# A change to a kernel

A Trainium2 kernel in Tile. Each change is traced through the code before it is run; then its result is given, and at the end why.

## The inputs

From the reference program:

~~~python
D_MODEL = 1024
BATCH = 1
SEQ = 256
DEPTH = 1
D_CONV = D_MODEL // 2
D_POOL = D_MODEL // 2
D_SC = D_MODEL // 2
CONV_A_K = 31
SC_K = 3
POOL_WINDOWS = (2, 4, 8, 16)
N_POOL_GROUPS = len(POOL_WINDOWS)
POOL_GROUP_DIM = D_POOL // N_POOL_GROUPS
POOL_OUT_DIM = D_MODEL // N_POOL_GROUPS
MAX_WINDOW = max(POOL_WINDOWS)
N_BRANCH = 3
PROJ_SPLITS = (D_CONV, 2 * D_CONV, 2 * D_CONV + D_POOL, 2 * D_CONV + D_POOL + D_SC,
               2 * D_CONV + D_POOL + 2 * D_SC, 2 * D_CONV + D_POOL + 3 * D_SC)
D_IN_PROJ = 2 * D_CONV + D_POOL + 3 * D_SC + N_BRANCH * D_MODEL
N_MEM = 256
XATTN_HEADS = 4
XATTN_HEAD_DIM = D_MODEL // XATTN_HEADS
MOE_GROUPS = 4
EXPERTS_PER_GROUP = 4
N_EXPERTS = MOE_GROUPS * EXPERTS_PER_GROUP
EXPERT_TOP_K = 2
D_EXPERT = D_MODEL // 4
EPS = 1e-6
GRID_W = 64
ATT_HEADS = 8
ATT_KV_HEADS = 2
ATT_HEAD_DIM = 64
ATT_Q_DIM = ATT_HEADS * ATT_HEAD_DIM
ATT_KV_DIM = ATT_KV_HEADS * ATT_HEAD_DIM
ATT_BLOCK = 128
ROPE_THETA = 10000.0
X_HEADS = 4
def setup_inputs(seed=0):
    out = dict(first_inputs(seed))
    for name, value in second_inputs(seed + 1).items():
        if name != "x":
            out[name + "_2"] = value
    return out
def setup_inputs(seed=0):
    import zlib
    import numpy as np
    out = dict(_drawn_inputs(seed))
    spreads = {}
    factors = {'pool_scale': 3.448,
     'norm_x_g': 8.0,
     'norm_mem_g': 3.503,
     'b_rg': 28.109,
     'b_re': 22.265,
     'q_norm_g_2': 8.0,
     'k_norm_g_2': 6.54,
     'conv_b_2': 3.912,
     'hg_lb_2': 2.778,
     'hg_out_norm_g_2': 3.006}
    for name, (base, spread) in spreads.items():
        noise = np.random.default_rng([zlib.crc32(name.encode()), seed]).standard_normal(out[name].shape)
        drawn = base * np.exp(spread * noise) if base else spread * noise
        out[name] = jnp.asarray(drawn.astype(out[name].dtype))
    for name, factor in factors.items():
        out[name] = (out[name] * factor).astype(out[name].dtype)
    return out
~~~

## The kernel

This version passes the check below. Parts that the changes do not touch are left out, as marked.

~~~python
import copy
from contextlib import ExitStack, contextmanager
import numpy as np
import concourse.bacc as bacc
import concourse.bass as bass
import concourse.tile as tile
from concourse import mybir
from concourse.bass_utils import run_bass_kernel_spmd
F32 = mybir.dt.float32
F32R = mybir.dt.float32r
U8 = mybir.dt.uint8
AF = mybir.ActivationFunctionType
# ... lines 13 to 15 left out
P = 128
T = 256
D = 1024
EPS = 1e-6
PE = ("pe", None)
LEVELS = (1, 2, 4, 8, 16, 32, 64)
def _blk(*starts):
    return np.concatenate([np.arange(s, s + P) for s in starts])
def _aq_rows():
    return np.concatenate([np.arange(h * 64, h * 64 + 64) for b in range(4) for h in (b, b + 4)])
def weight_plan():
    plan = []
# ... lines 28 to 35 stand in the diff
    lin("w_xkv", quads(0, 1), 8)
    lin("w_in", [_blk(0, 128, 512, 640), _blk(256, 384, 768, 896)], 8)
    lin("w_in", [_blk(2560, 2688, 1536, 1664), _blk(2816, 2944, 1792, 1920)], 8)
    lin("w_in", quads(2048, 1), 8)
    lin("w_in", quads(3072 + 2048, 2), 8)
# ... lines 41 to 48 stand in the diff
    lin("w_xq", quads(0, 2), 8)
    lin("w_xkv", quads(1536, 1), 8)
# ... lines 51 to 67 stand in the diff
    lin("w_out_2", quads(0, 2), 8, rows=np.concatenate([aq, np.arange(512, 1024)]))
    lin("w_xkv_2", quads(1024, 1), 8)
    lin("w_xq_2", quads(0, 2), 8)
    lin("w_xkv_2", quads(1536, 1), 8)
    lin("w_xo_2", quads(0, 2), 8)
    def up(i):
        lin("w_up_2", [_blk(i * P, (i + 1) * P, 2816 + i * P, 2816 + (i + 1) * P)], 8)
    up(0)
# ... lines 76 to 82 stand in the diff
        ("pool_scale", 8), ("conv_c_w", 12), ("norm_x_g", 8), ("norm_mem_g", 8), ("norm_ffn_g", 8),
        ("norm_f_g", 8), ("pre_mix_g_2", 8), ("q_norm_g_2", 1), ("k_norm_g_2", 1), ("hg_lb_2", 16),
        ("hg_out_norm_g_2", 1), ("post_mix_g_2", 8), ("pre_x_g_2", 8), ("mem_norm_g_2", 8),
        ("post_x_g_2", 8), ("pre_ffn_g_2", 8), ("conv_w_2", 132), ("conv_b_2", 44), ("post_ffn_g_2", 8)]
VOFF = {}
# ... lines 88 to 94 left out
        self.hi, self.lo, self.nk = hi, lo, nk
# ... lines 96 to 100 left out
class Task:
    def __init__(self, gen, prio, ready):
        self.gen, self.prio, self.ready = gen, prio, ready
        self.pe, self.on, self.done, self.busy = False, None, False, False
    def at(self):
        t = 0.0 if self.on is None else self.on()
        return None if t is None or self.busy else max(self.ready, t)
def size(ap):
    n = 1
    for s in ap.shape[1:]:
# ... lines 111 to 116 stand in the diff
    @staticmethod
    def span(ap):
        row = ap.ap[0][0]
        lo = ap.offset % row
        return ap.tensor.name, lo, lo + sum(s * (n - 1) for s, n in ap.ap[1:]) + 1
    def when(self, reads, writes=(), eng=None):
        t = 0.0
        for aps, every in ((reads, False), (writes, True)):
# ... lines 125 to 134 stand in the diff
        for ap in writes:
            name, lo, hi = self.span(ap)
            l = [e for e in self.log.get(name, ()) if not (lo <= e[0] and e[1] <= hi)]
            l.append([lo, hi, end, True, eng])
            self.log[name] = l
        for ap in reads:
            name, lo, hi = self.span(ap)
            l = self.log.setdefault(name, [])
            for e in l:
                if not e[3] and e[4] == eng and e[0] == lo and e[1] == hi:
                    e[2] = max(e[2], end)
# ... lines 146 to 152 stand in the diff
    def born(self, name, t):
        self.log[name] = [[0, 1 << 30, t, False, None]]
class Engine:
    BASE = (AF.Copy, AF.Identity, AF.Square)
    def __init__(self, clock, eng, key):
        self.clock, self.eng, self.key = clock, eng, key
    def __getattr__(self, name):
        fn = getattr(self.eng, name)
        def call(out, *args, **kw):
            c = self.clock
            reads = [x for x in list(args) + [v for k, v in kw.items() if k != "accum_out"] if isinstance(x, bass.AP)]
            writes = [out] + [kw[k] for k in ("accum_out",) if k in kw]
            n = max([size(out)] + [size(x) for x in reads])
            if self.key == "dve":
                cost = 0.069 + n / 960.0 * (6.7 if name == "reciprocal" else 1.0)
                if name in ("scalar_tensor_tensor", "tensor_scalar") and any(size(x) == 1 for x in reads) and n > 1:
                    cost += 0.06
            else:
                cost = 0.093 + n / 1200.0
                f = next((x for x in args if isinstance(x, AF)), AF.Copy)
                if f not in self.BASE and f != c.func:
                    cost += 1.28
                    c.func = f
            c.issue(self.key, cost, reads, writes)
            return fn(out, *args, **kw)
# ... lines 178 to 184 stand in the diff
        self.ctx, self.tc, self.nc, self.a = ctx, tc, tc.nc, aps
        self.dbg = dbg or {}
        self.c = Clock()
        self.V = Engine(self.c, tc.nc.vector, "dve")
        self.S = Engine(self.c, tc.nc.scalar, "act")
        self.rings = {}
        pool = lambda name, bufs, **kw: ctx.enter_context(tc.tile_pool(name=name, bufs=bufs, **kw))
        self.cpool = pool("const", 1)
        self.stg = pool("stg", self.STG)
# ... lines 194 to 197 left out
        self.pm = pool("pm", 4, space=PSUM)
# ... lines 199 to 214 stand in the diff
        self.uid += 1
        return f"{s}{self.uid}"
    def tile(self, pool, shape, dt, tag, bufs):
        t = pool.tile(shape, dt, tag=tag, name=self.name(tag), bufs=bufs)
        name, ring = t.tensor.name, self.rings.setdefault((id(pool), tag), [])
        if len(ring) >= bufs:
            old = min(ring, key=self.c.used)
            self.c.born(name, self.c.used(old))
            ring.remove(old)
        ring.append(name)
        return t
# ... lines 226 to 234 left out
    def v4(self, dt=F32):
        return self.t4(dt).rearrange("p (a t) -> p a t", a=4)
# ... lines 237 to 244 left out
    def t2(self, tag="t2", bufs=2, pool=None):
        return self.tile(pool or self.sml, [P, 2, T], F32, tag, bufs)
    def col(self, w, tag="col", bufs=8):
        return self.tile(self.sml, [P, 16 if tag == "col" else 8], F32, tag, bufs)[:, :w]
    def row(self, tag, bufs=1, pool=None):
        return self.tile(pool or self.sml, [P, T], F32, tag, bufs)
    def vec(self, name, i, n=1):
        o, _ = VOFF[name]
        return self.vecs[:, o + i:o + i + n]
# ... lines 254 to 266 left out
        t.busy, self.c.last = True, 0.0
# ... lines 268 to 275 left out
    def runnable(self, t, late=False):
        at = t.at()
# ... lines 278 to 282 left out
    def wait(*ts):
        yield None, lambda: max(t.ready for t in ts) if all(t.done for t in ts) else None
    def splits(self, urgent):
        c, f = self.c, self.c.free
# ... lines 287 to 296 stand in the diff
                due = self.now + sum(self.cost(x) for x in range(self.used, n))
                if at > max(f[eng], self.now) + 0.4 or start + 1.2 + self.MARGIN < due - (1.2 if eng == "act" else 0.0):
                    continue
            elif at > max(f[eng], self.now) + 0.2 or f[eng] > self.now + self.AHEAD:
# ... lines 301 to 304 left out
    def split_weight(self, eng, n, src):
        w = src.shape[1]
        if eng == "act":
            hi = self.tile(self.wsp, [P, 1024], F32R, "whi", self.HI)[:, :w]
            self.S.copy(hi, src)
            self.whi[n] = hi
            self.n_hi += 1
        else:
            lo = self.tile(self.wsp, [P, 1024], F32R, "wlo", self.LO)[:, :w]
# ... lines 314 to 334 stand in the diff
        self.c.issue("dma", size(out) * P * 4 / 348e3, [], [out], lag=2.0)
# ... lines 336 to 349 left out
    def need(self, t, until=None):
        while t is not None and not t.done and not (until and until()):
# ... lines 352 to 354 left out
            at = [x.at() - (0 if x.pe else self.AHEAD) for x in self.tasks if x.at() is not None]
            at = [x for x in at if x > self.now]
            if at:
                f["pe"] = min(at)
            else:
                x = next((x for x in [t] + self.tasks if x.at() is not None), None)
                if x is not None:
                    self.step(x)
                else:
# ... lines 364 to 371 stand in the diff
    def bank(self, n=1):
        def free():
            if len(self.live) + n > self.BANKS:
                return None
            ring = self.rings.get((id(self.pm), "m"), [])
            old = sorted(self.c.used(x) for x in ring if x not in self.live)
            return old[max(0, n - 1 - (self.BANKS - len(ring)))] if len(ring) + n > self.BANKS else 0.0
# ... lines 379 to 384 stand in the diff
        return b
    def bank_now(self):
        while len(self.live) >= self.BANKS:
            self.need(self.tasks[0], lambda: len(self.live) < self.BANKS)
# ... lines 389 to 397 left out
    def evac(self, gen, act=None, ks=(), prio=0):
        t = self.spawn(gen, prio)
        self.gowner[-1] = t
        if act is not None:
            for k in ks:
# ... lines 403 to 409 stand in the diff
                self.force()
        hi, lo = self.whi.pop(self.used), self.wlo.pop(self.used)
        self.used += 1
        return [(hi[:, k * ncol:(k + 1) * ncol], lo[:, k * ncol:(k + 1) * ncol]) for k in range(nk)]
# ... lines 414 to 416 left out
    def settle(self, aps, out):
        at = self.c.when(aps, [out])
        while at > self.now + 0.1 and self.advance():
# ... lines 420 to 434 stand in the diff
                self.settle((whi, wlo, act.hi[:, k], act.lo[:, k]), ps)
                for m in range(nm):
                    ms = slice(m * P, (m + 1) * P)
                    self.mm(ps[:, m], whi[:, ms], act.hi[:, k], k == 0 and m % 2 == 0, False)
                    self.mm(ps[:, m], whi[:, ms], act.lo[:, k], False, False)
                    self.mm(ps[:, m], wlo[:, ms], act.hi[:, k], False, k == nk - 1)
                k += 1
                self.run()
# ... lines 443 to 449 stand in the diff
                self.settle((whi, wlo, act.hi[:, k], act.lo[:, k]), ps)
                w = whi.shape[1]
                for i in range(2):
                    o = ps[:, i * 512:i * 512 + w]
                    tk = slice(i * P, (i + 1) * P)
# ... lines 455 to 460 left out
    def new_act(self, nk=8):
# ... lines 462 to 480 left out
        self.S.activation(seed, ms, AF.Abs_reciprocal_sqrt, bias=self.eps)
        self.V.scalar_tensor_tensor(a, ms, EPS, seed, op0=ALU.add, op1=ALU.mult)
        self.V.scalar_tensor_tensor(a, a, -0.5, seed, op0=ALU.mult, op1=ALU.mult)
        self.V.scalar_tensor_tensor(out, a, 1.5, seed, op0=ALU.add, op1=ALU.mult)
# ... lines 485 to 487 left out
        def add(self, x, gain=None):
# ... lines 489 to 503 left out
    def mean_col(self, out, acc, start=False):
# ... lines 505 to 508 left out
    def rms(self, acc, r, rc=None):
# ... lines 510 to 519 left out
        self.unbank(b)
# ... lines 521 to 527 stand in the diff
                if k == 4:
                    yield None, lambda: self.c.when([m[:, 4:8]])
                self.split_gain(act, m, self.vec(gname, k), k)
# ... lines 531 to 539 left out
    def k_proj(self, name, act, g, kT, rt, r):
        ps = self.lin(name, act)
        def ev():
            yield from self.wait(rt)
# ... lines 544 to 547 left out
    def v_proj(self, name, act, g, v, rt, rc):
        ps = self.lin_tok(name, act)
        def ev():
            yield from self.wait(rt)
# ... lines 552 to 557 left out
        self.V.tensor_reduce(nb, ps, axis=AX.X, op=ALU.max)
# ... lines 559 to 569 left out
    def scales(self, rt, rc, by):
        sc = [self.col(2, "scl", 4) for _ in range(2)]
        def gen():
            yield from self.wait(rt)
# ... lines 574 to 576 left out
    def transpose_p(self, p):
# ... lines 578 to 582 left out
        pT = self.t2("probT", 2, self.ph[0])
        yield
        self.S.copy(pT, bt)
        self.unbank(b)
# ... lines 587 to 592 stand in the diff
            for j in range(2):
                self.mm(s[:, i], q[:, 2 * (h % 2) + j, i * P:(i + 1) * P], kT[:, 2 * h + j], i == 0 and j == 0, j == 1)
        yield
# ... lines 596 to 608 stand in the diff
    def xattn(self, name, act, rt, rc, kT, v, kdep, vdep, fill):
# ... lines 610 to 612 left out
        def ev(q, ps):
# ... lines 614 to 623 left out
        fill()
        return out
    def consts(self):
# ... lines 627 to 636 stand in the diff
        self.seg64 = c[:, 640:768]
# ... lines 638 to 673 stand in the diff
    PAIRS = (slice(0, 2), slice(2, 4))
    def mixer(self, act, mem, kproj):
        V, S = self.V, self.S
        w = "w_in"
        apad = self.pad(286)
# ... lines 679 to 704 left out
        def conv_c():
            for b in range(4):
                yield from self.wait(*c_done[:b // 2 + 1])
# ... lines 708 to 717 left out
        def cb_ev(ps):
            yield from self.wait(cconv)
            for g, s in enumerate(self.PAIRS):
                V.tensor_mul(cc[:, s], ps[:, s], cc[:, s])
# ... lines 722 to 734 stand in the diff
            return out
        g2 = gates()
        merged = [self.v4() for _ in range(2)]
        mdep = [None, None]
        def c_out(g, ps):
            yield from self.wait(g2[g][1])
# ... lines 741 to 755 left out
        def pool_task():
            yield from self.wait(ud)
# ... lines 758 to 774 left out
                    yield
# ... lines 776 to 782 stand in the diff
                t = self.t2()
                for i in range(2):
                    m = s.start + i
                    V.scalar_tensor_tensor(t[:, i], ps[:, m], self.vec("pool_scale", 4 * g + m),
# ... lines 787 to 803 stand in the diff
            yield from self.wait(g0[g][1], mdep[g])
            for j, s in enumerate(self.PAIRS):
                t = self.t2("ev", 2)
                V.tensor_mul(t, ps[:, s], g0[g][0][:, s])
# ... lines 808 to 814 left out
        return mact
# ... lines 816 to 829 stand in the diff
        self.mean_bc(mu, acc, self.ones512)
        yield
        for s in self.PAIRS:
            V.tensor_sub(acc[:, s], acc[:, s], self.bc(mu, 2))
# ... lines 834 to 872 left out
    def rms_task(self, st, after, r, rc=None, prio=0):
        def gen():
            yield from self.wait(after)
# ... lines 876 to 881 left out
        V = self.V
        b4 = lambda t: t.to_broadcast([P, 2, 4])
        mx, oh, im = self.pc(1), self.pc(4), self.pc(1)
        V.tensor_reduce(mx, src, axis=AX.X, op=ALU.max)
        V.tensor_tensor(oh, src, b4(mx), op=ALU.is_ge)
        V.tensor_mul(oh, oh, self.idx4[:, None, :].to_broadcast([P, 2, 4]))
        V.tensor_reduce(im, oh, axis=AX.X, op=ALU.max)
        V.tensor_tensor(oh, oh, b4(im), op=ALU.is_equal)
        return mx, oh
    def route(self, rc, sel):
        V, S = self.V, self.S
# ... lines 893 to 927 left out
        V.tensor_reduce(rk, rm, axis=AX.X, op=ALU.add)
# ... lines 929 to 938 left out
        V.tensor_reduce(sg, eg, axis=AX.X, op=ALU.add)
        l2 = self.pc(4)
        V.scalar_tensor_tensor(l2, oh1, -3.0e38, ls, op0=ALU.mult, op1=ALU.add)
        _, oh2 = self.first_max(l2)
        V.tensor_add(oh1, oh1, oh2)
        V.tensor_mul(ex, ex, oh1)
        V.tensor_reduce(s2, ex, axis=AX.X, op=ALU.add)
# ... lines 946 to 970 left out
    def up_mm(self, h, xh, xl, wb, k, nk=8):
        for whi, wlo in wb:
            self.mm(h, xh[:, k], whi, k == 0, False)
            self.mm(h, xh[:, k], wlo, False, False)
            self.mm(h, xl[:, k], whi, False, k == nk - 1)
            k += 1
        return k
    def down_mm(self, y, ea, k, whi, wlo, first, last):
        for half in range(2):
            o, cs = y[:, half * 512:(half + 1) * 512], slice(half * 512, (half + 1) * 512)
# ... lines 981 to 983 left out
    def overflow(self, xh, xl, loads):
        V, S = self.V, self.S
        p = self.ph[0]
        ohg, rk = self.routed
        past = p.tile([P, 2, 1], F32, name="past")
# ... lines 989 to 1000 stand in the diff
        for g in range(4):
            sel = p.tile([P, 2, P], F32R, tag="osel", name=self.name("osel"))
            selT = p.tile([P, T], F32R, tag="oselT", name=self.name("oselT"))
            for i in range(2):
                V.tensor_scalar(sel[:, i], self.iota, past[:, i], ohg[:, i, g:g + 1], op0=ALU.is_equal, op1=ALU.mult)
# ... lines 1006 to 1011 left out
            xg = p.tile([P, 2, 8, P], F32R, tag="oxg", name=self.name("oxg"))
            for k in range(8):
                b = bank()[:, :P]
                self.gather(b, xh, xl, sel, k)
                self.gather_split(xg[:, 0, k], xg[:, 1, k], b, k)
# ... lines 1017 to 1033 stand in the diff
            V.tensor_sub(yt[:, 1], y, yt[:, 0])
            for half in range(2):
# ... lines 1036 to 1046 left out
        self.S.activation(hi, ps, AF.Copy, scale=g)
        self.V.scalar_tensor_tensor(lo, ps, g, hi, op0=ALU.mult, op1=ALU.subtract)
    def moe(self, st, xdone, fill):
        V, S = self.V, self.S
# ... lines 1051 to 1053 left out
        xh, xl = [self.t8(F32R).rearrange("p a t -> p (a t)").rearrange("p (i d) -> p i d", i=2) for _ in range(2)]
        sel = p.tile([P, 2, 4, P], F32R, name="sel")
        sc = p.tile([P, 4, 8], F32, name="sc")
        self.most = p.tile([P, 1], mybir.dt.int32, name="most")
        def xtok():
            for half in range(2):
                yield from self.wait(xdone[half])
                for i in range(2):
# ... lines 1062 to 1065 left out
                    cs = slice(half * 512, half * 512 + 512)
# ... lines 1067 to 1070 left out
        def routing():
            yield from self.wait(rt)
# ... lines 1073 to 1075 left out
        fill()
# ... lines 1077 to 1098 stand in the diff
    def experts(self, xh, xl, sel, sc):
        V, S = self.V, self.S
# ... lines 1101 to 1155 left out
        last = None
        nxt = hidden(0)
        for e in range(16):
# ... lines 1159 to 1168 left out
            if e % 4 == 3:
                last = self.spawn(combine(e // 4, y, last), 0)
        self.need(last)
        self.gowner = []
# ... lines 1173 to 1181 stand in the diff
                st.add(x[:, k:k + 2])
                yield
        def start():
            yield from self.wait(rt)
# ... lines 1186 to 1207 left out
        def fill():
            vd[1] = self.v_proj("w_xkv", mem, 1, v, mt, rmc)
# ... lines 1210 to 1215 left out
        _, st, xd = self.residual("w_xo", o, None)
# ... lines 1217 to 1223 left out
    def between(self, dn):
        V, x = self.V, self.x
# ... lines 1226 to 1261 left out
        def scale():
            yield from self.wait(t)
# ... lines 1264 to 1270 left out
    def mixer2(self, act, rt, r, rc):
        V, S = self.V, self.S
# ... lines 1273 to 1296 left out
        def f_ev(d, ps):
            yield from self.wait(rt, bt)
# ... lines 1299 to 1325 left out
        def g_ev(ps):
            yield from self.wait(deps["k"])
# ... lines 1328 to 1330 left out
        self.evac(g_ev(self.lin(w, act, 1, nm=1)))
# ... lines 1332 to 1344 left out
        while any(t in self.tasks for t in self.pairs):
            self.need(next(t for t in self.pairs if t in self.tasks))
        return mact
    def gqa(self, qa, ka, vt, deps):
        V, S = self.V, self.S
# ... lines 1350 to 1355 stand in the diff
            for j in range(2):
                rows = slice(64 * j, 64 * j + 64)
                for i in range(2):
                    self.mm(sc[j][:, i], rq[rows, b, i * P:(i + 1) * P], rk[rows, 0], i == 0, True)
            yield
            for j in range(2):
                p = yield from self.softmax(sc[j], *self.eighth)
                probs.append(p)
# ... lines 1364 to 1374 stand in the diff
            o = ob[:, :T]
            for j in range(2):
# ... lines 1377 to 1382 stand in the diff
            mact.mark(b)
            self.unbank(ob)
        ones = ((ka[:, None], rk, "k_norm_g_2", "k"), (qa[:, 0:2], rq[:, 0:2], "q_norm_g_2", "a"),
                (qa[:, 2:4], rq[:, 2:4], "q_norm_g_2", "a"))
        for n_, (x, y, g, d) in enumerate(ones):
            yield from self.wait(deps[d])
            n = x.shape[1]
            w = n * T
            sq = self.t2("sq", 2)[:, :n]
# ... lines 1392 to 1395 left out
            rr = self.t2("ev", 2)
# ... lines 1397 to 1410 left out
    def hgrn(self, f, kk, qq, q, vt, sg, deps):
        V, S = self.V, self.S
        flat = lambda t: t.rearrange("p a t -> p (a t)")
        yield from self.wait(*deps["f"], deps["q"])
# ... lines 1415 to 1417 left out
        at = self.t8().rearrange("p (i n) t -> p i n t", i=2)
# ... lines 1419 to 1483 left out
        yield from self.wait(*deps["v"], self.sgd)
        for n in range(0, 4, 2):
            bb = yield from self.bank()
            b = bb.rearrange("p (a t) -> p a t", a=2)
            for j in range(2):
                for i in range(2):
# ... lines 1490 to 1503 stand in the diff
            V.scalar_tensor_tensor(o, o, self.vec("hg_out_norm_g_2", 0), rr, op0=ALU.mult, op1=ALU.mult)
# ... lines 1505 to 1507 left out
    def lin_post(self, name, act, gname, gnext, fill=None, col=False):
        y, st = self.t8(), self.Sum(self, "macc")
        def ev(g, ps):
# ... lines 1511 to 1519 left out
    def post(self, y, st, after, gname, gnext, fill=None, col=False):
# ... lines 1521 to 1525 left out
        def fin():
            yield from self.wait(rt)
# ... lines 1528 to 1557 left out
        for _ in range(2):
# ... lines 1559 to 1568 left out
    def ffn(self, act, rt, r):
        V, S = self.V, self.S
        self.warm(AF.Silu)
        def hidden(i, ps, ea):
            yield from self.wait(rt)
# ... lines 1574 to 1625 left out
        def fill(g):
            vd[g] = self.v_proj("w_xkv_2", mem2, g, v, self.mt2, self.rmc2)
# ... lines 1628 to 1662 left out
    masks = np.zeros((P, 7, P), np.float32)
# ... lines 1664 to 1666 left out
def layout(inp):
# ... lines 1668 to 1672 left out
    cols = []
    for name, n in VECS:
# ... lines 1675 to 1681 left out
        else:
            b = a.reshape(n, P).T
        cols.append(b)
    out["vecs"] = np.ascontiguousarray(np.concatenate(cols, axis=1))
    wr = np.concatenate([g["w_rg"][0], g["w_re"][0]], axis=1)
# ... lines 1687 to 1699 stand in the diff
        parts.append(w.reshape(-1, P, n).transpose(1, 0, 2).reshape(-1))
    out["wstream"] = np.concatenate(parts)
    out["cst"], out["masks"] = constants()
    return out
def kernel(**inputs):
    arrays = layout(inputs)
    nc = bacc.Bacc("TRN2", target_bir_lowering=False, num_devices=1)
    aps = {k: nc.dram_tensor(k, a.shape, mybir.dt.from_np(a.dtype), kind="ExternalInput").ap()
# ... lines 1708 to 1714 left out
~~~

## The check

Each version is built for the chip and then run in the instruction-level simulator with its race detector on. The run must end, and the outputs must be finite and agree with the reference within bounds. A version can fail by a data race, a semaphore race, a deadlock, NaN or inf, wrong values, a read of memory that it has not written, or a refusal by the build. The simulator fills memory that was never written with NaN and refuses most reads of bytes that still belong to an earlier tile. Tile gives a tile its slot at its first write; tiles of one tag take their slots in the order in which the code first writes them, while other ready work may be reordered; a deadlock over slots is found when the kernel is built.

## Change 1, to the kernel above

~~~diff
--- before.py
+++ after.py
@@ -28,8 +28,8 @@
     def lin(name, groups, nk, rows=None):
         rows = np.arange(nk * P) if rows is None else rows
         for cols in groups:
-            for k in range(0, nk, 4):
-                plan.append((name, None, rows[k * P:(k + 4) * P], cols, 2))
+            for k in range(0, nk, 2):
+                plan.append((name, None, rows[k * P:(k + 2) * P], cols))
     def quads(base, n):
         return [np.arange(base + i * 512, base + i * 512 + 512) for i in range(n)]
     lin("w_xkv", quads(1024, 1), 8)
@@ -41,8 +41,9 @@
     lin("w_c_out", quads(0, 2), 4)
     lin("w_in", quads(1024, 1), 8)
     lin("w_in", quads(3072 + 1024, 2), 8)
-    plan.append(("w_pool_grp", None, np.arange(P), np.arange(1024), 1))
-    lin("w_in", quads(3072, 2), 8)
+    for cols in quads(0, 2):
+        plan.append(("w_pool_grp", None, np.arange(P), cols))
+        lin("w_in", [3072 + cols], 8)
     lin("w_xkv", quads(512, 1), 8)
     lin("w_a_out", quads(0, 2), 4)
     lin("w_o", quads(0, 2), 8)
@@ -51,17 +52,18 @@
     lin("w_xo", quads(0, 2), 8)
     lin("w_xkv_2", quads(0, 2), 8)
     def gate_up(e):
-        for k in range(0, 8, 4):
-            plan.append(("w_e_gu", e, np.arange(k * P, (k + 4) * P), np.arange(512), 2))
+        for k in range(0, 8, 2):
+            plan.append(("w_e_gu", e, np.arange(k * P, (k + 2) * P), np.arange(512)))
     gate_up(0)
     for e in range(16):
         if e < 15:
             gate_up(e + 1)
-        plan.append(("w_e_down", e, np.arange(256), np.arange(1024), 2))
+        for k in range(2):
+            plan.append(("w_e_down", e, np.arange(k * P, (k + 1) * P), np.arange(1024)))
     lin("w_in_2", [np.arange(1280, 1792), np.arange(1792, 2304), np.arange(768, 1280)], 8)
     aq = _aq_rows()
     lin("w_in_2", [aq, np.concatenate([np.arange(512, 640), np.arange(2816, 3200)])], 8)
-    plan.append(("w_in_2", None, np.arange(1024), np.arange(3200, 3328), 1))
+    plan.append(("w_in_2", None, np.arange(1024), np.arange(3200, 3328)))
     tok = np.concatenate([np.arange(640, 768), np.arange(2304, 2816)])
     for half in (tok[:320], tok[320:]):
         lin("w_in_2", [half], 8)
@@ -76,7 +78,8 @@
     for i in range(0, 22, 2):
         if i < 20:
             up(i + 2)
-        plan.append(("w_down_2", None, np.arange(i * P, (i + 2) * P), np.arange(1024), 2))
+        for k in range(i, i + 2):
+            plan.append(("w_down_2", None, np.arange(k * P, (k + 1) * P), np.arange(1024)))
     return plan
 PLAN = weight_plan()
 VECS = [("norm_mix_g", 8), ("conv_a_w", 124), ("conv_a_b", 4), ("ln_a_g", 4), ("ln_a_b", 4),
@@ -111,6 +114,7 @@
         n *= s
     return n
 class Clock:
+    LAG = 0.13
     def __init__(self):
         self.free = {"pe": 0.0, "dve": 0.0, "act": 0.0, "dma": 2.0}
         self.log, self.last, self.func = {}, 0.0, None
@@ -125,10 +129,10 @@
             for ap in aps:
                 name, lo, hi = self.span(ap)
                 for e in self.log.get(name, ()):
-                    if (every or e[3]) and e[4] != eng and e[0] < hi and lo < e[1] and e[2] > t:
-                        t = e[2]
+                    if (every or e[3]) and e[0] < hi and lo < e[1] and not e[4] == eng == "pe":
+                        t = max(t, e[2] + (self.LAG + (0.12 if eng == "pe" else 0.0) if e[4] else 0.0))
         return t
-    def issue(self, eng, cost, reads, writes, lag=0.06):
+    def issue(self, eng, cost, reads, writes, lag=0.0):
         end = max(self.free[eng], self.when(reads, writes, eng)) + cost
         self.free[eng] = end
         end += lag
@@ -146,7 +150,7 @@
                     break
             else:
                 l.append([lo, hi, end, False, eng])
-        self.last = max(self.last, end)
+        self.last = max(self.last, end + self.LAG)
         return end
     def used(self, name):
         return max((e[2] for e in self.log.get(name, ())), default=0.0)
@@ -178,7 +182,7 @@
         return call
 class Net:
     BANKS = 4
-    HI, LO, STG = 4, 3, 3
+    HI, LO, STG = 4, 3, 6
     AHEAD = 1.5
     MARGIN = 2.0
     def __init__(self, ctx, tc, aps, dbg=None):
@@ -199,16 +203,12 @@
         self.uid = 0
         self.tasks = []
         self.gowner = []
-        self.live = []
-        self.pieces, self.offs = [], []
-        off = 0
-        for i, (name, _e, rows, cols, npc) in enumerate(PLAN):
-            nk, nc_ = (1, 1024) if name == "w_pool_grp" else (len(rows) // P, len(cols))
-            w = nk * nc_
-            for j in range(npc):
-                self.pieces.append((name, i, j, nk // npc if npc > 1 else nk, nc_, w // npc, off, w))
-            self.offs.append(off)
-            off += P * w
+        self.live, self.held = [], {}
+        self.pieces, off = [], 0
+        for name, _, rows, cols in PLAN:
+            nk, nc_ = len(rows) // P, len(cols)
+            self.pieces.append((name, nk, nc_, off))
+            off += P * nk * nc_
         self.used = self.n_dma = self.n_hi = self.n_lo = 0
         self.stage, self.whi, self.wlo = {}, {}, {}
     def name(self, s):
@@ -287,10 +287,9 @@
         for n, eng, lim in ((self.n_lo, "dve", self.LO - 1), (self.n_hi, "act", self.HI - 1)):
             if n >= min(self.used + lim, len(self.pieces)) or (eng == "dve" and n >= self.n_hi):
                 continue
-            _, i, j, _, _, w, _, _ = self.pieces[n]
-            if i not in self.stage:
+            if n not in self.stage:
                 continue
-            src = self.stage[i][:, j * w:(j + 1) * w]
+            src = self.stage[n]
             at = c.when([src] + ([self.whi[n]] if eng == "dve" else []))
             start = max(f[eng], at)
             if urgent:
@@ -314,21 +313,18 @@
             self.V.tensor_sub(lo, src, self.whi[n])
             self.wlo[n] = lo
             self.n_lo += 1
+            del self.stage[n]
             self.load()
     def cost(self, n):
-        name, w = self.pieces[n][0], self.pieces[n][5]
-        return w / 1024 * (1.3 if name.startswith("w_e") else 2.6)
+        name, nk, nc, _ = self.pieces[n]
+        return nk * nc / 1024 * (1.3 if name.startswith("w_e") else 2.7)
     def load(self):
-        while self.n_dma < len(PLAN):
-            done = self.pieces[self.n_lo][1] if self.n_lo < len(self.pieces) else len(PLAN)
-            if self.n_dma >= done + self.STG:
-                return
-            i = self.n_dma
-            p = next(x for x in self.pieces if x[1] == i)
-            s = self.tile(self.stg, [P, 2048], F32, "stg", self.STG)
-            src = self.a["wstream"][p[6]:p[6] + P * p[7]].rearrange("(p w) -> p w", p=P)
-            self.dma(self.nc.sync, s[:, :p[7]], src)
-            self.stage[i] = s
+        while self.n_dma < min(self.n_lo + self.STG, len(self.pieces)):
+            _, nk, nc, off = self.pieces[self.n_dma]
+            w = nk * nc
+            s = self.tile(self.stg, [P, 1024], F32, "stg", self.STG)[:, :w]
+            self.dma(self.nc.sync, s, self.a["wstream"][off:off + P * w].rearrange("(p w) -> p w", p=P))
+            self.stage[self.n_dma] = s
             self.n_dma += 1
     def dma(self, eng, out, in_):
         eng.dma_start(out, in_)
@@ -364,8 +360,7 @@
                     self.force()
     def force(self):
         n, eng = (self.n_lo, "dve") if self.n_lo < self.n_hi else (self.n_hi, "act")
-        _, i, j, _, _, w, _, _ = self.pieces[n]
-        self.split_weight(eng, n, self.stage[i][:, j * w:(j + 1) * w])
+        self.split_weight(eng, n, self.stage[n])
     def drain(self, *ts):
         for t in ts:
             self.need(t)
@@ -379,6 +374,9 @@
         yield "pe", free
         bs = [self.bank_tile() for _ in range(n)]
         return bs[0] if n == 1 else bs
+    def acquire(self, tag, n, most):
+        yield None, lambda: 0.0 if self.held.get(tag, 0) + n <= most else None
+        self.held[tag] = self.held.get(tag, 0) + n
     def bank_tile(self):
         b = self.tile(self.pm, [P, 512], F32, "m", 4)
         self.live.append(b.tensor.name)
@@ -403,7 +401,7 @@
                 act.dep[k] = t
         return t
     def take(self, name):
-        nm, _, _, nk, ncol, _, _, _ = self.pieces[self.used]
+        nm, nk, ncol, _ = self.pieces[self.used]
         assert nm == name, (nm, name)
         while self.n_lo <= self.used:
             if not self.advance():
@@ -420,15 +418,15 @@
             pass
     def mm(self, out, lhsT, rhs, start, stop):
         n = size(rhs)
-        slow = rhs.dtype == F32 or n < 192
-        self.c.issue("pe", n * (4 if slow else 1) / 2350.0, [lhsT, rhs], [out])
+        slow = rhs.dtype == F32
+        self.c.issue("pe", 0.004 + n * (4 if slow else 1) / 2400.0, [lhsT, rhs], [out])
         self.nc.tensor.matmul(out, lhsT, rhs, start=start, stop=stop, skip_group_check=True)
     def transpose(self, out, in_, ident):
         self.c.issue("pe", 0.213, [in_], [out])
         self.nc.tensor.transpose(out, in_, ident)
     def lin(self, name, act, npc=4, nm=4):
         ps = self.gtile()
-        nk, k = sum(self.pieces[self.used + i][3] for i in range(npc)), 0
+        nk, k = sum(self.pieces[self.used + i][1] for i in range(npc)), 0
         for _ in range(npc):
             for whi, wlo in self.take(name):
                 self.block(act, k)
@@ -443,7 +441,7 @@
         return ps
     def lin_tok(self, name, act, npc=4):
         ps = self.gtile().rearrange("p a t -> p (a t)")
-        nk, k = sum(self.pieces[self.used + i][3] for i in range(npc)), 0
+        nk, k = sum(self.pieces[self.used + i][1] for i in range(npc)), 0
         for _ in range(npc):
             for whi, wlo in self.take(name):
                 self.block(act, k)
@@ -521,7 +519,7 @@
     def memory(self, mem, gname, act, r=None, rc=None):
         m, st = self.t8(), self.Sum(self, "macc")
         for k in range(0, 8, 4):
-            self.dma(self.nc.gpsimd, m[:, k:k + 4], mem[:, k:k + 4])
+            self.dma(self.nc.sync, m[:, k:k + 4], mem[:, k:k + 4])
         def parts():
             yield None, lambda: self.c.when([m[:, 0:4]])
             for k in range(8):
@@ -587,6 +585,7 @@
         return pT
     def xhead(self, h, q, kT, v, out, deps, vdep, sc):
         yield from self.wait(*deps)
+        yield from self.acquire("prob", 1, 4)
         b = yield from self.bank()
         s = b.rearrange("p (a t) -> p a t", a=2)
         for i in range(2):
@@ -596,13 +595,16 @@
         p = yield from self.softmax(s, *sc)
         self.unbank(b)
         yield None, lambda: vdep[h // 2].ready if vdep[h // 2] is not None and vdep[h // 2].done else None
+        yield from self.acquire("probT", 1, 2)
         pT = yield from self.transpose_p(p)
+        self.held["prob"] -= 1
         b = yield from self.bank()
         o = b.rearrange("p (a t) -> p a t", a=2)
         for d in range(2):
             for m in range(2):
                 c = h * 256 + d * P
                 self.mm(o[:, d], v[:, m, c:c + P], pT[:, m], d == 0 and m == 0, m == 1)
+        self.held["probT"] -= 1
         yield
         self.split(out, 2 * h, 2, o)
         self.unbank(b)
@@ -627,10 +629,23 @@
         nc, a = self.nc, self.a
         self.x = self.cpool.tile([P, 8, T], F32, name="xT")
         self.vecs = self.cpool.tile([P, NV], F32, name="vecs")
-        nc.scalar.dma_start(self.vecs, a["vecs"])
-        self.dma(nc.scalar, self.x, a["xT"])
-        c = self.cpool.tile([P, a["cst"].shape[1]], F32, name="cst")
-        nc.gpsimd.dma_start(c, a["cst"])
+        self.dma(nc.scalar, self.vecs, a["vecs"])
+        const = lambda name, w, v: self.fill(self.cpool.tile([P, w], F32, name=name), v)
+        self.eps = const("eps", 1, EPS)
+        self.ones1024 = const("ones1024", P, 1.0 / 1024)
+        self.scrap = const("scrap", 1, 0.0)
+        self.eighth = [const("eighth", 2, 1.0 / 8), const("neighth", 2, -1.0 / 8)]
+        self.ones512 = const("ones512", P, 1.0 / 512)
+        self.ones128 = const("ones128", P, 1.0 / 128)
+        self.ones = const("ones", P, 1.0)
+        self.idx4 = self.cpool.tile([P, 4], F32, name="idx4")
+        for j in range(4):
+            nc.gpsimd.memset(self.idx4[:, j:j + 1], 4.0 - j)
+        self.wr = self.cpool.tile([P, 8, 20], F32, name="wr")
+        self.wr32 = self.cpool.tile([P, 8, 20], F32, name="wr32")
+        self.br = self.cpool.tile([P, 20], F32, name="br")
+        self.masks = self.cpool.tile([P, 7, P], U8, name="masks")
+        c = self.cst = self.cpool.tile([P, a["cst"].shape[1]], F32, name="cst")
         self.ident = c[:, 0:128]
         self.cos = c[:, 128:384]
         self.sin = c[:, 384:640]
@@ -638,36 +653,21 @@
         self.invc = c[:, 768:832].rearrange("p (b t) -> p b t", b=4)
         self.iota = c[:, 832:960]
         self.tri = c[:, 960:1088]
-        self.wr32 = self.cpool.tile([P, 8, 20], F32, name="wr32")
-        nc.gpsimd.dma_start(self.wr32, a["w_r"])
-        self.br = self.cpool.tile([P, 20], F32, name="br")
-        nc.gpsimd.dma_start(self.br, a["b_r"].partition_broadcast(P))
-        self.masks = self.cpool.tile([P, 7, P], U8, name="masks")
+    def fill(self, t, v):
+        self.nc.gpsimd.memset(t, v)
+        return t
+    def late_consts(self):
+        nc, a = self.nc, self.a
+        self.dma(nc.sync, self.cst, a["cst"])
+        self.dma(nc.sync, self.wr32, a["w_r"])
+        self.dma(nc.sync, self.br, a["b_r"].partition_broadcast(P))
         m32 = self.t8().rearrange("p a t -> p (a t)")[:, :7 * P].rearrange("p (l t) -> p l t", l=7)
-        nc.gpsimd.dma_start(m32, a["masks"])
+        self.dma(nc.sync, m32, a["masks"])
         nc.gpsimd.tensor_copy(self.masks, m32)
-        self.eps = self.cpool.tile([P, 1], F32, name="eps")
-        nc.gpsimd.memset(self.eps, EPS)
-        self.eighth = [self.cpool.tile([P, 2], F32, name=n) for n in ("eighth", "neighth")]
-        for t, b in zip(self.eighth, (1.0 / 8, -1.0 / 8)):
-            nc.gpsimd.memset(t, b)
-        self.scrap = self.cpool.tile([P, 1], F32, name="scrap")
-        self.ones1024 = self.cpool.tile([P, P], F32, name="ones1024")
-        nc.gpsimd.memset(self.ones1024, 1.0 / 1024)
-        self.ones512 = self.cpool.tile([P, P], F32, name="ones512")
-        nc.gpsimd.memset(self.ones512, 1.0 / 512)
-        self.ones128 = self.cpool.tile([P, P], F32, name="ones128")
-        nc.gpsimd.memset(self.ones128, 1.0 / 128)
-        self.idx4 = self.cpool.tile([P, 4], F32, name="idx4")
-        for j in range(4):
-            nc.gpsimd.memset(self.idx4[:, j:j + 1], 4.0 - j)
-        self.ones = self.cpool.tile([P, P], F32, name="ones")
-        nc.gpsimd.memset(self.ones, 1.0)
-        self.wr = self.cpool.tile([P, 8, 20], F32, name="wr")
-    def late_consts(self):
+        yield
         for k in range(8):
             self.V.tensor_scalar(self.wr[:, k], self.wr32[:, k], self.vec("norm_ffn_g", k), None, op0=ALU.mult)
-        yield
+            yield
     def show(self, key, t):
         if key in self.dbg:
             self.nc.sync.dma_start(self.dbg[key], t)
@@ -722,13 +722,13 @@
                 self.split(cact, 2 * g, 2, cc[:, s])
                 yield
         self.evac(cb_ev(ps), cact, range(4))
-        def gates():
+        def gates(n=2):
             out = []
             def ev(ps, sg):
                 for s in self.PAIRS:
                     S.activation(sg[:, s], ps[:, s], AF.Sigmoid)
                     yield
-            for g in range(2):
+            for _ in range(n):
                 ps = self.lin(w, act)
                 sg = self.v4()
                 out.append((sg, self.evac(ev(ps, sg))))
@@ -776,7 +776,6 @@
         pt = self.spawn(pool_task(), 1)
         g1 = gates()
         self.need(pt)
-        (whi, wlo), = self.take("w_pool_grp")
         def p_out(g, ps, dep):
             yield from self.wait(g1[g][1], dep)
             for s in self.PAIRS:
@@ -787,17 +786,18 @@
                                            g1[g][0][:, m], op0=ALU.mult, op1=ALU.mult)
                 V.tensor_add(merged[g][:, s], merged[g][:, s], t)
                 yield
+        g0 = []
         for g in range(2):
             ps = self.gtile()
+            (whi, wlo), = self.take("w_pool_grp")
             for m in range(4):
-                j = 4 * g + m
-                ms, k = slice(j * P, (j + 1) * P), j // 2
+                ms, k = slice(m * P, (m + 1) * P), 2 * g + m // 2
                 self.mm(ps[:, m], whi[:, ms], pact.hi[:, k], m % 2 == 0, False)
                 self.mm(ps[:, m], whi[:, ms], pact.lo[:, k], False, False)
                 self.mm(ps[:, m], wlo[:, ms], pact.hi[:, k], False, True)
             self.run()
             mdep[g] = self.evac(p_out(g, ps, mdep[g]))
-        g0 = gates()
+            g0 += gates(1)
         kproj()
         mact = self.new_act()
         def a_out(g, ps):
@@ -816,14 +816,17 @@
     def conv_a(self, apad, done, aact):
         V, S = self.V, self.S
         acc = self.v4()
-        for b in range(4):
-            yield from self.wait(done[b // 2])
-            w = lambda j: self.vec("conv_a_w", b * 31 + j)
-            S.activation(acc[:, b], apad[:, b, 0:T], AF.Identity, scale=w(0), bias=self.vec("conv_a_b", b))
+        for g in range(2):
+            yield from self.wait(done[g])
+            bs = (2 * g, 2 * g + 1)
+            w = lambda b, j: self.vec("conv_a_w", b * 31 + j)
+            for b in bs:
+                S.activation(acc[:, b], apad[:, b, 0:T], AF.Identity, scale=w(b, 0), bias=self.vec("conv_a_b", b))
             yield
             for j in range(1, 31):
-                V.scalar_tensor_tensor(acc[:, b], apad[:, b, j:j + T], w(j), acc[:, b],
-                                       op0=ALU.mult, op1=ALU.add)
+                for b in bs:
+                    V.scalar_tensor_tensor(acc[:, b], apad[:, b, j:j + T], w(b, j), acc[:, b],
+                                           op0=ALU.mult, op1=ALU.add)
                 yield
         b = yield from self.bank()
         mu, var = b[:, :T], b[:, T:]
@@ -989,12 +992,12 @@
         V.tensor_scalar(past, rk, float(-P), None, op0=ALU.add)
         bank = lambda: self.pm.tile([P, 512], F32, tag="m", name=self.name("m_"))
         gt = lambda: self.pg.tile([P, 4, T], F32, tag="g", name=self.name("g_"))
-        def load(off, j):
+        def load(n):
             s = p.tile([P, 1024], F32, tag="ost", name=self.name("ost"))
             hi = p.tile([P, 1024], F32R, tag="ohi", name=self.name("ohi"))
             lo = p.tile([P, 1024], F32R, tag="olo", name=self.name("olo"))
-            w = self.a["wstream"][off:off + P * 2048].rearrange("(p j w) -> p j w", p=P, j=2)
-            self.nc.sync.dma_start(s, w[:, j])
+            off = self.pieces[n][3]
+            self.nc.sync.dma_start(s, self.a["wstream"][off:off + P * 1024].rearrange("(p w) -> p w", p=P))
             S.copy(hi, s)
             V.tensor_sub(lo, s, hi)
             return hi, lo
@@ -1017,17 +1020,16 @@
             y = gt().rearrange("p a t -> p (a t)")
             for e in range(4):
                 h, k = bank(), 0
-                up0, up1, down = loads[4 * g + e]
-                for off in (up0, up1):
-                    for j in range(2):
-                        hi, lo = load(off, j)
-                        k = self.up_mm(h, xg[:, 0], xg[:, 1], [(hi[:, c * 512:(c + 1) * 512],
-                                                               lo[:, c * 512:(c + 1) * 512]) for c in range(2)], k)
+                ups, downs = loads[4 * g + e]
+                for n in ups:
+                    hi, lo = load(n)
+                    k = self.up_mm(h, xg[:, 0], xg[:, 1], [(hi[:, c * 512:(c + 1) * 512], lo[:, c * 512:(c + 1) * 512])
+                                                           for c in range(2)], k)
                 ea = self.new_ea()
                 for _ in self.expert_hidden(h, sc, e, ea):
                     pass
                 for k in range(2):
-                    hi, lo = load(down, k)
+                    hi, lo = load(downs[k])
                     self.down_mm(y, ea, k, hi, lo, e == 0 and k == 0, e == 3 and k == 1)
             yt = p.tile([P, 2, 1024], F32R, tag="oy", name=self.name("oy"))
             S.copy(yt[:, 0], y)
@@ -1077,22 +1079,15 @@
         self.drain(ro, xt)
         while self.tasks:
             self.need(self.tasks[0])
-        loads = [self.offs[i] for i, x in enumerate(PLAN) if x[0] in ("w_e_gu", "w_e_down")]
-        order = []
-        up = lambda e: order.extend([(e, 0), (e, 1)])
-        up(0)
-        for e in range(16):
-            if e < 15:
-                up(e + 1)
-            order.append((e, 2))
-        at = {x: o for x, o in zip(order, loads)}
+        of = lambda nm, e: [i for i, x in enumerate(PLAN) if x[:2] == (nm, e)]
+        loads = [(of("w_e_gu", e), of("w_e_down", e)) for e in range(16)]
         ET = mybir.EngineType
         most = self.nc.values_load(self.most[0:1, 0:1], engines=[ET.PE, ET.Activation, ET.DVE, ET.SP],
                                    min_val=0, max_val=T)
         clock = copy.deepcopy(self.c.__dict__)
         with self.phase("ovf"):
             with self.tc.If(most > P):
-                self.overflow(xh, xl, [[at[(e, j)] for j in range(3)] for e in range(16)])
+                self.overflow(xh, xl, loads)
         self.c.__dict__.update(clock)
         with self.phase("moe1"):
             return self.experts(xh, xl, sel, sc)
@@ -1173,9 +1168,10 @@
         return dn
     def block1(self):
         x = self.x
-        self.load()
         mem, rm, rmc = self.new_act(), self.row("rm"), self.col(2, "rmc", 1)
         mt = self.memory(self.a["memT"], "norm_mem_g", mem, rm, rmc)
+        self.load()
+        self.dma(self.nc.sync, x, self.a["xT"])
         act, st, r = self.new_act(), self.Sum(self), self.row("r", 2)
         def squares():
             for k in range(0, 8, 2):
@@ -1350,6 +1346,7 @@
         rq, rk = self.v4(), self.row("rk", 1, self.ph[0])[:, None]
         self.pairs, self.mact = [], None
         def pair(b):
+            yield from self.acquire("prob", 2, 4)
             bs = yield from self.bank(2)
             sc = [x.rearrange("p (a t) -> p a t", a=2) for x in bs]
             probs = []
@@ -1364,11 +1361,13 @@
                 self.unbank(bs[j])
                 yield
             yield from self.wait(*deps["v"])
+            yield from self.acquire("probT", 2, 2)
             pTs = []
             for j in range(2):
                 pT = yield from self.transpose_p(probs[j])
                 pTs.append(pT)
                 yield
+            self.held["prob"] -= 2
             yield None, lambda: None if self.mact is None else 0.0
             mact = self.mact
             ob = yield from self.bank()
@@ -1377,6 +1376,7 @@
                 rows = slice(64 * j, 64 * j + 64)
                 for m in range(2):
                     self.mm(o[rows], vt[:, m, 64 * j:64 * j + 64], pTs[j][:, m], m == 0, m == 1)
+            self.held["probT"] -= 2
             yield
             S.copy(mact.hi[:, b], o)
             V.tensor_sub(mact.lo[:, b], o, mact.hi[:, b])
@@ -1490,14 +1490,14 @@
                     self.mm(b[:, j], vt[:, i, 128 + (n + j) * P:128 + (n + j + 1) * P], at[:, i, n + j],
                             j == 0 and i == 0, i == 1)
             yield
-            sq, o = self.t2("sq", 2), self.t2("ev", 2)
+            sq, buf = self.t2("sq", 2), self.v4()
+            o, rr = buf[:, 0:2], buf[:, 2:4]
             S.activation(sq, b, AF.Square)
             S.copy(o, b)
             self.unbank(bb)
             mb = yield from self.bank()
             self.mm(mb, self.ones128, flat(sq), True, True)
             yield
-            rr = self.t2("ev", 2)
             self.rsqrt(flat(rr), mb, 512)
             self.unbank(mb)
             yield
@@ -1687,13 +1687,13 @@
     out["w_r"] = np.ascontiguousarray(wr.reshape(8, P, 20).transpose(1, 0, 2))
     out["b_r"] = np.concatenate([g["b_rg"][0], g["b_re"][0]])
     parts = []
-    for name, e, rows, cs, _ in PLAN:
+    for name, e, rows, cs in PLAN:
         if name == "w_pool_grp":
-            w = g[name][0].transpose(1, 0, 2).reshape(P, 1024)
+            w = g[name][0].transpose(1, 0, 2).reshape(P, 1024)[:, cs]
         elif name == "w_e_gu":
             w = np.concatenate([g["w_e_gate"][0, e], g["w_e_up"][0, e]], axis=1)[rows]
         elif name == "w_e_down":
-            w = g[name][0, e]
+            w = g[name][0, e][rows]
         else:
             w = g[name][0][rows][:, cs]
         n = w.shape[1]
~~~

### Trace

1. Hunks in order.
 - `lin`, `gate_up`, `w_e_down`, `w_down_2` in `weight_plan`: each plan entry becomes one piece. `w_pool_grp` becomes two 512-column entries, each followed by a `w_in` quad.
 - `Clock`: new `LAG`, same-engine waits counted, `lag=0.0`. Estimates only.
 - `STG` 3→6 with `stg` tiles [P,1024]; pieces are `(name, nk, nc, off)`; `stage` is keyed by piece and deleted after the low split.
 - `force`, `take`, `lin`, `lin_tok`: tuple indices. `mm`: cost only.
 - `memory`: loads move to sync.
 - `acquire`/`held` for tags `prob` (4) and `probT` (2) in `xhead` and `pair`.
 - `consts`/`late_consts`: constant DMAs move into the generator; new `fill`, `self.cst`.
 - `gates(n)`, the pool loop, `conv_a` interleave.
 - `overflow`/`moe`: loads by piece index.
 - `block1`: `load()` after `memory`, then x on sync.
 - `hgrn`: `o` and `rr` are halves of one `v4`.
 - `layout`: matching slices.

2. Widths of pieces. `lin` with nk=8 and 512 columns gives 4 entries of 2*512 = 1024 words. nk=4 (`w_c_out`) gives 2 entries. The 320-column halves give 640. `np.arange(1024)` rows × 128 columns gives 8*128 = 1024. Pool gives 1*512. Down gives 1*1024. All fit `[P, 1024]`. The old scheme cut 4-block entries in two, so the piece sequence is the same except at the pool.

3. Does the stream match the reader? `layout` writes P*nk*nc words per entry through `w.reshape(-1, P, n).transpose(1, 0, 2)`, partition outermost. `load` reads `off:off + P * w` as "(p w)" and `off += P * nk * nc`. The pool slice `.reshape(P, 1024)[:, cs]` is [128,512], so nk=1. The w_e_down slice `[rows]` is [128,1024]. They agree.

4. Pool order. The plan gives pool0, w_in 3072..3583, pool1, w_in 3584..4095. The code for g=0 takes `w_pool_grp`, then `gates(1)` takes 4 `w_in` pieces; g=1 repeats. `g0` ends with two pairs, read as `g0[g][1]`. Column check: old j=4g+m used columns j*P and k=j//2. New columns are m*P within slice g, and k=2g+m//2. For g=1, m=3: old j=7, k=3; new k=3, column 512+384. Equal.

5. Could the new order strand a `v4`? `g0[0]`'s `sg` may be written while `g1`'s two gates still await `p_out`. Previously the `g0[0]` gate could overlap `g1[1]`. At most one further live `v4` results, for a short while. The buffer count of that tag is in left-out lines, so this stays a possible slot cycle, not a shown one.

6. Stage ring, 6 slots. First trip: n_lo=0, loads 0..5. After the low split of 0, n_lo=1 and load 6 is traced. Its slot's former readers (`S.copy(hi, src)` and `tensor_sub`) are both already traced, because `n >= self.n_hi` bars a low split ahead of the high one. Middle: n_lo=50 loads 55, reusing that of 49. Last: bounded by `len(self.pieces)`. Does `del self.stage[n]` hurt a later read? The high split of n came earlier, and `force` picks low only when `n_lo < n_hi`. Space is 6*4 KiB = 24 KiB against 3*8 KiB. The same.

7. Queues. `memory` now issues on sync ahead of weight loads. A load of `m` that waits for a t8 slot holds the weight DMAs behind it. Those it waits on are earlier in trace order and use weights whose loads are earlier in sync's order, so no cycle forms from the queue alone. Landing order is not assumed: the Trainium skill's DMA page says two DMAs on one queue are not ordered, and the dependencies here are semaphores that the framework places on each tile.

8. `acquire`. The condition is tested, then the increment runs on resumption. `xhead`: prob +1, released after `transpose_p`; probT +1, released after the last matmul that reads `pT`. Four heads hold 4 of 4 prob; heads 0 and 1 wait on `vdep[0]`, heads 2 and 3 on `vdep[1]`, neither of which needs prob. `pair`: +2 of 4, then +2 of 2 probT. Pair 0 may hold probT while `self.mact is None`; its prob count is already returned, so pairs 1 and 2 fill prob and wait. `mact` is set by the main line, not by a pair. No bank is held during either wait (`self.unbank(bs[j])` comes before). Counts return to zero. The guards remove a possible slot cycle: formerly two pairs could want four `probT` tiles.

9. Constants. `eps`, `ones1024`, `eighth`, `ones512`, `ones128`, `ones`, `idx4` are written by gpsimd memsets inside `consts`. `vecs` is loaded there too. `self.x` is loaded in `block1` before `squares` is defined, and `memory` does not read x. `cst`, `wr32`, `br` and `masks` are written when `late_consts` first steps. Who reads `cst` first? `invc` presumably in `pool_task`, `ident` in `transpose_p`, both inside or after the mixer. The place that starts `late_consts` is left out; all its loads stand before the first `yield`, so one step traces them. Was that generator already scheduled? The old one also had a `yield`, and its `wr` had to exist by `route`. A start after `pool_task` would be a read of unwritten bytes, but no printed line shows it.

10. `m32` takes a `t8` tile in that step and is read at once by `gpsimd.tensor_copy` to U8, so it frees without any later task. Its DMA is F32 to F32, so sync is legal (casts alone need the gpsimd path). `b_r.partition_broadcast` repeats a source only, also legal.

11. `conv_a`. Each `acc[:, b]` still gets its activation and then taps 1..30 in order; the two blocks use disjoint columns. `done[g]` equals the old `done[b // 2]`. The in-place chain on the vector engine needs a wait, since the Trainium skill's VectorE page says DRAIN does not make a read-after-write safe; the framework tracks `acc` and places it.

12. `hgrn`. `buf[:, 0:2]` and `buf[:, 2:4]` are disjoint [P,2,256] views, and `flat(rr)` merges contiguous dims to 512. `o` is written by `S.copy`, `rr` by `rsqrt`, before the multiply reads both. The n=0 buffer has no reader from n=2.

13. Overflow. `of("w_e_gu", e)` yields 4 indices and `of("w_e_down", e)` 2, and piece index equals plan index. `up_mm` advances k by 2 per load to 8; `downs[k]` serves k=0,1. Offsets are `self.pieces[n][3]`, the offset field. `experts` still meets 4 and 2 pieces per expert.

14. Clock. `not e[4] == eng == "pe"` excludes only PE after PE. It changes trace order, not values; `settle` ends when `advance()` returns false. A different order can still meet a slot cycle among short-lived tags, but none is demonstrated.

15. Weighing. No certain fault appears. The riskiest new access is the first read of `cst`, closed only insofar as all its loads precede the first `yield` of `late_consts`. Next is a slot cycle from the reordered gates or the new `v4` in `hgrn`. The forecast is a pass, with a build-time deadlock as the main alternative.

Verdict before the run: it passes the check (chance of passing: 73 in 100).

### Result

The version passed the check.

## Why change 1 passed

A near version deadlocked:

~~~text
DeadlockException: Deadlock detected!
Tile m1532_8433 (needed by I-8434, InstMatmult from kernel.py::420) is waiting for a slot of tag 'm' of pool 'pm' (bufs=4); all of that tag's slots are held by m1518_8392, m1519_8393, m1529_8420, m1530_8426.
Tile probT1531_8431 (needed by I-8432, InstTensorCopy from kernel.py::181) is waiting for a slot of tag 'probT' of pool 'mix2' (bufs=2); all of that tag's slots are held by probT1525_8409, probT1528_8419.
If the tiles on a line above must be live at the same time, raise bufs= for their tag or give some of them another tag.
  line 1699, in kernel: with tile.TileContext(nc) as tc:
~~~

From that version to this one (the hunks that bear on the fault; 2 others are left out):

~~~diff
--- before.py
+++ after.py
@@ -204,5 +204,5 @@
         self.tasks = []
         self.gowner = []
-        self.live = []
+        self.live, self.held = [], {}
         self.pieces, off = [], 0
         for name, _, rows, cols in PLAN:
@@ -375,4 +375,7 @@
         bs = [self.bank_tile() for _ in range(n)]
         return bs[0] if n == 1 else bs
+    def acquire(self, tag, n, most):
+        yield None, lambda: 0.0 if self.held.get(tag, 0) + n <= most else None
+        self.held[tag] = self.held.get(tag, 0) + n
     def bank_tile(self):
         b = self.tile(self.pm, [P, 512], F32, "m", 4)
@@ -583,4 +586,5 @@
     def xhead(self, h, q, kT, v, out, deps, vdep, sc):
         yield from self.wait(*deps)
+        yield from self.acquire("prob", 1, 4)
         b = yield from self.bank()
         s = b.rearrange("p (a t) -> p a t", a=2)
@@ -592,5 +596,7 @@
         self.unbank(b)
         yield None, lambda: vdep[h // 2].ready if vdep[h // 2] is not None and vdep[h // 2].done else None
+        yield from self.acquire("probT", 1, 2)
         pT = yield from self.transpose_p(p)
+        self.held["prob"] -= 1
         b = yield from self.bank()
         o = b.rearrange("p (a t) -> p a t", a=2)
@@ -599,4 +605,5 @@
                 c = h * 256 + d * P
                 self.mm(o[:, d], v[:, m, c:c + P], pT[:, m], d == 0 and m == 0, m == 1)
+        self.held["probT"] -= 1
         yield
         self.split(out, 2 * h, 2, o)
@@ -1340,4 +1347,5 @@
         self.pairs, self.mact = [], None
         def pair(b):
+            yield from self.acquire("prob", 2, 4)
             bs = yield from self.bank(2)
             sc = [x.rearrange("p (a t) -> p a t", a=2) for x in bs]
@@ -1354,4 +1362,5 @@
                 yield
             yield from self.wait(*deps["v"])
+            yield from self.acquire("probT", 2, 2)
             pTs = []
             for j in range(2):
@@ -1359,4 +1368,5 @@
                 pTs.append(pT)
                 yield
+            self.held["prob"] -= 2
             yield None, lambda: None if self.mact is None else 0.0
             mact = self.mact
@@ -1367,4 +1377,5 @@
                 for m in range(2):
                     self.mm(o[rows], vt[:, m, 64 * j:64 * j + 64], pTs[j][:, m], m == 0, m == 1)
+            self.held["probT"] -= 2
             yield
             S.copy(mact.hi[:, b], o)
~~~

The place most likely to break was the two-slot `probT` ring, written from a PSUM bank out of the four-slot `m` ring.

In the near version no count held a transpose back until a `probT` slot was sure to come free; only the four banks limited how many were under way. Its message shows both `probT` slots held by `probT1525` and `probT1528`, a third tile `probT1531` waiting, all four `m` slots held, and `m1532` waiting for one. Likely `m1530` is the bank of the transpose whose copy into `probT1531` cannot run, while the readers that would free the older `probT` tiles stand behind the bank shortage. The message does not name those readers.

Here `self.acquire("probT", 2, 2)` in `pair` and `self.acquire("probT", 1, 2)` in `xhead` come before `transpose_p`, so before its bank is taken. The count drops only after the output matmuls that read `pT` are traced. A third `probT` tile is therefore first written only when an older tile's last reader already stands ahead of it in the code.

The score banks were returned by `self.unbank` before that wait, so a waiting task holds none of them. `acquire("prob", …, 4)` bounds the probabilities in the same way, and its count returns after the transposes.

The rule comes from the message and the stated slot behaviour: a tile waiting for a slot must not stand ahead of the reader that frees it where that reader waits for this tile or for work behind it.

On a chip. No chip run of this version is shown, and a pass in the simulator leaves that open.

The trace in hindsight. Step 8 decided it: it checked both counters and their release points, saw that no bank is held during either wait, and noted that "two pairs could want four `probT` tiles". The near version's message bears out that risk.

No step's conclusion is false. Step 10's aside that "casts alone need the gpsimd path" is too narrow, since the Trainium skill's DMA page ties accumulation during a DMA to that path too; these loads do neither. Recounted: 2*512 = 1024 words in the largest pieces, six 4 KiB stage slots against three of 8 KiB, and 4 and 2 pieces per expert all hold.

Step 15 ranked the `cst` read and the gates above this ring, although step 8 had the real risk. Steps 5 and 9 rested on left-out lines; so did step 8's word that `mact` is set by the main line, and step 7's claim about earlier trace order was partly a guess. The pass settles the doubts about `cst`, the gates and the `hgrn` buffer for this build and simulator only.

To carry over. When independently scheduled tasks share a small tile ring and a PSUM ring, and can together want more tiles of the tile ring at once than it has slots, check that each reserves its place in the tile ring before taking the bank it copies from, and gives it back only after the last reader is traced.
